# A change to a kernel

A Trainium2 kernel in Tile. Each change is traced through the code before it is run; then its result is given, and at the end why.

## The inputs

From the reference program:

~~~python
D_MODEL = 1024
BATCH = 1
SEQ = 512
DEPTH = 1
NORM_EPS = 1e-6
PLE_DIM = 256
RW_HEADS = 8
RW_HEAD_DIM = 64
RW_WIDTH = RW_HEADS * RW_HEAD_DIM
RW_DECAY_LORA = 64
RW_ICLR_LORA = 64
RW_GATE_LORA = 128
RW_GN_EPS = 64e-5
RW_COLS = 3 * RW_WIDTH + 2 * RW_DECAY_LORA + 2 * RW_ICLR_LORA + RW_GATE_LORA
MLA_HEADS = 8
MLA_NOPE_DIM = 64
MLA_ROPE_DIM = 32
MLA_V_DIM = 64
MLA_QK_DIM = MLA_NOPE_DIM + MLA_ROPE_DIM
MLA_Q_RANK = 256
MLA_KV_RANK = 128
MLA_COLS = MLA_Q_RANK + MLA_KV_RANK + MLA_ROPE_DIM
MLA_WIDTH = MLA_HEADS * MLA_V_DIM
ROPE_THETA = 10000.0
Q_BLOCK = 128
N_BRANCHES = 2
GATE_COLS = N_BRANCHES * D_MODEL
IN_COLS = RW_COLS + MLA_COLS + GATE_COLS
PEER_HEADS = 8
PEER_N_KEYS = 128
PEER_N_EXPERTS = PEER_N_KEYS * PEER_N_KEYS
PEER_TOPK = 16
PEER_QUERY_DIM = 256
PEER_HALF = PEER_QUERY_DIM // 2
TOKEN_BLOCK = 128
kernel_name = 'hybrid_rwkv7_mla_peer_block'
~~~

The reference program's inputs, by name, type and shape:

~~~text
x: float32 [1, 512, 1024]
p: float32 [1, 1, 512, 256]
positions: int32 [1, 512]
g_mix: float32 [1, 1024]
w_in: float32 [1, 1024, 4384]
rw_mu: float32 [1, 1920]
rw_w0: float32 [1, 2, 512]
rw_w2: float32 [1, 2, 64, 512]
rw_a0: float32 [1, 2, 512]
rw_a2: float32 [1, 2, 64, 512]
rw_g2: float32 [1, 128, 512]
rw_k_k: float32 [1, 512]
rw_k_a: float32 [1, 512]
rw_r_k: float32 [1, 512]
rw_gn_w: float32 [1, 512]
rw_gn_b: float32 [1, 512]
mla_g_qa: float32 [1, 256]
mla_w_qup: float32 [1, 256, 768]
mla_g_kva: float32 [1, 128]
mla_w_kvup: float32 [1, 128, 1024]
w_br_rwkv: float32 [1, 512, 1024]
w_br_mla: float32 [1, 512, 1024]
w_out: float32 [1, 1024, 1024]
g_ffn: float32 [1, 1024]
peer_w_q: float32 [1, 1024, 2048]
peer_sub_keys: float32 [1, 8, 2, 128, 128]
peer_u: float32 [1, 16384, 1024]
peer_v: float32 [1, 16384, 1024]
g_ple: float32 [1, 1024]
w_ple_gate: float32 [1, 1024, 1024]
w_ple_proj: float32 [1, 256, 1024]
g_final: float32 [1024]
~~~

## The kernel

This version passes the check below. Parts that the changes do not touch are left out, as marked.

~~~python
import itertools
import math
import numpy as np
import concourse.bass as bass
import concourse.tile as tile
from concourse import mybir
import concourse._compat as _compat
def _quiet(msg, *args, **kwargs):
    pass
_compat.warn_once_per_call_stack = _quiet
_compat.log.warn_once_per_call_stack = _quiet
F32 = mybir.dt.float32
F32R = mybir.dt.float32r
F16 = mybir.dt.float16
I32 = mybir.dt.int32
U32 = mybir.dt.uint32
AF = mybir.ActivationFunctionType
OP = mybir.AluOpType
AX = mybir.AxisListType
PSUM = bass.MemoryType.PSUM
DRAM = bass.MemoryType.DRAM
T, D = 512, 1024
NEXP = 16384
C0 = math.exp(-0.5)
_VEC = [("g_mix", 8), ("mu", 15), ("w0", 8), ("a0", 8), ("k_k", 4), ("k_a", 4), ("r_k", 4),
# ... lines 26 to 30 left out
NVEC = _o
def host_layout(x, p, positions, g_mix, w_in, rw_mu, rw_w0, rw_w2, rw_a0, rw_a2, rw_g2,
# ... lines 33 to 36 left out
    A = {}
# ... lines 38 to 47 left out
    vec = {"g_mix": cols(g_mix[0]), "mu": cols(rw_mu[0]), "w0": cols(rw_w0[0].reshape(-1)),
# ... lines 49 to 51 left out
           "inv": np.tile(inv, 8)[:, None]}
# ... lines 53 to 72 left out
    A["w_pg"] = c(w_ple_gate[0].reshape(8, 128, 1024))
    A["w_pp"] = c(w_ple_proj[0].reshape(2, 128, 1024))
    A["g_ple"] = c(g_ple)
    A["g_fin"] = c(g_final.reshape(1, 1024))
# ... lines 77 to 79 left out
def drive(main, fill):
    for need in main:
        while need > 0:
            got = next(fill, None)
            if got is None:
                break
            need -= got
def phase1(nc, tc, A, dbg):
    s = K()
    pool = tc.alloc_tile_pool
    s.const = const = pool(name="const", bufs=1)
    s.W = W = pool(name="w", bufs=2)
    s.WX, s.nw = None, 0
    vec = const.tile([128, NVEC], F32, name="vec")
    nc.sync.dma_start(vec, A["vecs"])
    s.V = V = lambda n, i: vec[:, VOFF[n] + i:VOFF[n] + i + 1]
    def wload(src, pl=None):
        raw = (pl or s.W).tile([128, 8, 128], F32, name="wraw", bufs=RAWB if pl else 3)
        nc.sync.dma_start(raw, src)
        s.nw += 1
        pl = pl or (s.WX if s.WX and s.nw % 3 == 0 else s.W)
        hi = pl.tile([128, 8, 128], F32R, name="whi")
        lo = pl.tile([128, 8, 128], F32R, name="wlo")
        nc.scalar.activation(hi, raw, AF.Copy)
        nc.vector.tensor_sub(lo, raw, hi.bitcast(F32))
        return hi, lo
    s.wload = wload
    def mm3(out, hi, lo, xh, xl, ks):
        n = len(ks)
        for i, (kw, kx) in enumerate(ks):
            nc.tensor.matmul(out, hi[:, kw], xh[:, kx], start=(i == 0), stop=False)
            nc.tensor.matmul(out, hi[:, kw], xl[:, kx], start=False, stop=False)
            nc.tensor.matmul(out, lo[:, kw], xh[:, kx], start=False, stop=(i == n - 1))
    s.mm3 = mm3
    def split(hi, lo, src):
        nc.scalar.activation(hi, src, AF.Copy)
        nc.vector.tensor_sub(lo, src, hi.bitcast(F32))
    s.split = split
    ones = const.tile([128, 128], F32, name="ones")
    nc.vector.memset(ones, 1.0)
    it = const.tile([128, 128], I32, name="it")
    nc.gpsimd.iota(it, pattern=[[1, 128]], base=0, channel_multiplier=-1)
    itf = const.tile([128, 128], F32, name="itf")
    nc.vector.tensor_copy(itf, it)
    s.ident = ident = const.tile([128, 128], F32, name="ident")
    nc.vector.tensor_scalar(ident, itf, 0.0, None, op0=OP.is_equal)
    mask = const.tile([128, 2, 64], F32, name="mask")
# ... lines 127 to 130 left out
    head2 = const.tile([128, 2], F32, name="head2")
    same = const.tile([128, 128], F32, name="same")
# ... lines 133 to 138 left out
    same64 = const.tile([128, 128], F32, name="same64")
# ... lines 140 to 142 left out
    def mm_tile(shape=(128, 512), tag="mm"):
        return (ppc if tag in "cu" else pp).tile(list(shape), F32, name=tag, tag=tag, bufs=1 if tag == "u" else None)
    s.mm_tile = mm_tile
    def col_sums(ps, sq, ind, first, last):
        for tb in range(4):
            nc.tensor.matmul(ps[:, tb], sq[:, tb * 128:tb * 128 + 128], ind, start=first and tb == 0,
                             stop=last and tb == 3)
    def rsqrt(dst, src, scale, eps, pl, tag):
        sh = list(src.shape)
        m = pl.tile(sh, F32, name=tag + "m", tag=tag + "m", bufs=2)
        r = pl.tile(sh, F32, name=tag + "r", tag=tag + "r", bufs=2)
        t = pl.tile(sh, F32, name=tag + "t", tag=tag + "t", bufs=2)
        nc.vector.tensor_scalar(m, src, scale, eps, op0=OP.mult, op1=OP.add)
        nc.scalar.activation(r, m, AF.Sqrt)
        nc.vector.reciprocal(r, r)
        nc.vector.tensor_mul(t, r, r)
        nc.vector.tensor_mul(t, t, m)
        nc.vector.tensor_scalar(t, t, -0.5, 1.5, op0=OP.mult, op1=OP.add)
        nc.vector.tensor_mul(dst, r, t)
    s.rsqrt = rsqrt
    def spread(ps, r, k, pl=None, tag="spr"):
        if k > 1:
            w = pl.tile([128, 4, k, 128 // k], F32, name="spr", tag=tag)
            nc.vector.tensor_copy(w, r[:, :, :, None].to_broadcast([128, 4, k, 128 // k]))
        for tb in range(4):
            lhs = r[:, tb].to_broadcast([128, 128]) if k == 1 else w[:, tb].rearrange("p k c -> p (k c)")
            nc.tensor.matmul(ps[:, tb * 128:tb * 128 + 128], lhs, ident, start=True, stop=True)
    s.BIG = XN = pool(name="xn", bufs=1, side="right")
    xh = XN.tile([128, 8, T], F32R, name="xh")
    xl = XN.tile([128, 8, T], F32R, name="xl")
    def norm_sum(ps, x, c, pl):
        sq = pl.tile([128, T], F32, name="sq")
        nc.scalar.activation(sq, x, AF.Square)
        col_sums(ps, sq, ones[:, 0:1], c == 0, c == 7)
    def norm_split(ps, src, gname, h, l, pl, keep=None):
        r = pl.tile([128, 4, 1], F32, name="rs")
        rsqrt(r, ps, 1.0 / D, 1e-6, pl, "ns")
        pr = s.mm_tile()
        spread(pr, r, 1)
        for c in range(8):
            xn = pl.tile([128, T], F32, name="xnt")
            nc.vector.scalar_tensor_tensor(xn, src[:, c], V(gname, c), pr, op0=OP.mult, op1=OP.mult)
            split(h[:, c], l[:, c], xn)
            if keep:
                keep(c, xn)
    s.norm_split = norm_split
    X0 = pool(name="x0", bufs=2)
    xT = X0.tile([128, 8, T], F32, name="xT", bufs=1)
    for c in range(8):
        nc.sync.dma_start(xT[:, c], A["xT"][:, c])
    ps = mm_tile((128, 4, 1))
# ... lines 194 to 197 left out
    def uchunk(oc, tag="mm"):
        hi, lo = wload(A["w_in"][oc])
        ps = mm_tile(tag=tag)
        mm3(ps, hi, lo, xh, xl, [(k, k) for k in range(8)])
        return ps
    UNS = 5200
    s.gdram = gdram = pool(name="gd", bufs=1, space=DRAM)
    gates_d = gdram.tile([16, 128, T], F32, name="gates_d")
    pk_d = gdram.tile([8, 128, 4096], F32, name="pk_d")
    v_d = gdram.tile([128, 8, 8, 64], F32, name="v_d")
    x_d = gdram.tile([128, 2, 32, 32], F32, name="x_d")
    xt_d = gdram.tile([128, 32, 32], F32, name="xt_d")
    MU = pool(name="mu", bufs=2)
    cqn = MU.tile([128, 3, T], F32, name="cqn", bufs=1)
    krs = MU.tile([64, T], F32, name="krs", bufs=1)
    R = pool(name="rw", bufs=1)
    WC = R.tile([128, 2, 4, 8], F32, name="wc")
    bonus = R.tile([128, 4, T], F32, name="bonus")
    lg = R.tile([128, T], F32, name="lg")
    Oa = R.tile([128, 4, T], F32, name="Oa")
    def prep():
        P = pool(name="prep", bufs=2)
        lw = P.tile([128, T], F32, name="lw", bufs=1)
        la = P.tile([128, T], F32, name="la", bufs=1)
        omu = P.tile([128, 15], F32, name="omu", bufs=1)
        hmu = P.tile([128, 15], F32, name="hmu", bufs=1)
# ... lines 224 to 226 left out
        oka = P.tile([128, 4], F32, name="oka", bufs=1)
        nc.vector.tensor_scalar(oka, vec[:, VOFF["k_a"]:VOFF["k_a"] + 4], -1.0, 1.0, op0=OP.mult, op1=OP.add)
        w2 = P.tile([128, 512], F32, name="w2", bufs=1)
        nc.gpsimd.dma_start(w2, A["w2"])
        a2 = P.tile([128, 512], F32, name="a2", bufs=1)
        nc.gpsimd.dma_start(a2, A["a2"])
        upad = [P.tile([128, T + 2], F32, name=f"upad{i}", bufs=1) for i in range(2)]
# ... lines 234 to 237 left out
        def shifted(oc, dst):
            ps = uchunk(oc)
            u = upad[cnt[0] % 2]
            cnt[0] += 1
            nc.scalar.activation(u[:, 1:T + 1], ps, AF.Copy, scale=hmu[:, oc:oc + 1])
            t = P.tile([128, T], F32, name="sht")
            nc.vector.tensor_add(t, u[:, 0:T], u[:, 2:T + 2])
            nc.vector.scalar_tensor_tensor(dst, ps, omu[:, oc:oc + 1], t, op0=OP.mult, op1=OP.add)
        reset = P.tile([128, 8, 64], F32, name="reset", bufs=1)
# ... lines 247 to 250 left out
        B = {}
        def new(name, key, shape=(128, T), bufs=2):
            B[key] = P.tile(list(shape), F32, name=name, bufs=bufs)
            return B[key]
        def u_k(c):
            kS = new("kS", ("k", c))
            kk = new("kk", ("kk", c))
            shifted(4 + c, kS)
            nc.scalar.mul(kk, kS, V("k_k", c))
            sq = P.tile([128, T], F32, name="sht")
            nc.scalar.activation(sq, kk, AF.Square)
            B["sq", c] = sq
        def k_norm(c):
# ... lines 264 to 266 left out
            n2 = P.tile([128, 4, 2], F32, name="n2")
            rn = P.tile([128, 4, 2], F32, name="rn")
            tn = P.tile([128, 4, 2], F32, name="tn")
# ... lines 270 to 281 left out
        def u_r(c):
            shifted(c, new("rS", ("r", c)))
        def u_v(c):
            shifted(8 + c, new("vS", ("v", c)))
        def w_a(c, d):
# ... lines 287 to 289 left out
            sg = P.tile([128, T], F32, name="sg", bufs=1)
# ... lines 291 to 295 left out
            L = P.tile([128, T], F32, name="L", bufs=1)
            nc.vector.tensor_tensor_scan(L, reset.rearrange("p c t -> p (c t)"), sg, 0.0, op0=OP.mult, op1=OP.add)
            E = new("E", ("E", c, d), (128, 8, 65))
# ... lines 299 to 303 left out
        def abkr(c, d):
            bi, ki = (0, 1) if d == 0 else (1, 0)
            BK = new("bk", ("bk", c, d), (128, 8, 2, 64))
            AR = new("ar", ("ar", c, d), (128, 8, 2, 64))
# ... lines 308 to 310 left out
            nb = P.tile([128, T], F32, name="nb", bufs=1)
# ... lines 312 to 314 left out
            kd = P.tile([128, T], F32, name="kd", bufs=1)
# ... lines 316 to 325 left out
        def gram(c, d):
            AR = B["ar", c, d]
            BKf = B["bk", c, d].rearrange("p c a t -> p c (a t)")
            for q in range(2):
                sl = slice(q * 64, q * 64 + 64)
                gm = P.tile([128, 8, 128], F32, name="gm")
# ... lines 332 to 342 left out
        def bkt_(c, d):
            BKf = B["bk", c, d].rearrange("p c a t -> p c (a t)")
            bkt = P.tile([128, 8, 128], F32, name="bkt", bufs=1)
            for half in range(2):
                pt = mm_tile((128, 4, 128), tag="c")
                for i in range(4):
                    nc.tensor.transpose(pt[:, i], BKf[:, half * 4 + i], ident)
                nc.scalar.activation(bkt[:, half * 4:half * 4 + 4], pt, AF.Copy)
            o = 2048 + (d * 4 + c) * 128
            nc.gpsimd.dma_start(pk_d[:, :, o:o + 128].rearrange("k s t -> s k t"), bkt)
        def v_t(c):
            vS = B["v", c]
            vRS = P.tile([128, 8, 2, 64], F32, name="vRS", bufs=1)
            nc.vector.tensor_copy(vRS[:, :, 0], vS[:, ::-1].rearrange("p (c t) -> p c t", t=64))
            nc.gpsimd.tensor_copy(vRS[:, :, 1], vS.rearrange("p (c t) -> p c t", t=64))
            vtok = P.tile([128, 8, 128], F32, name="vtok", bufs=1)
# ... lines 359 to 365 left out
            t = P.tile([128, T], F32, name="sht")
# ... lines 367 to 402 left out
    def inverse():
        UX = CH.tile([128, 2, 2, 32, 32], F32, name="UX", bufs=1)
        U, X = UX[:, 0], UX[:, 1]
        tmp = CH.tile([128, 2, 256], F32, name="xtmp", tag="sw", bufs=1)
# ... lines 407 to 421 left out
        XTt = CH.tile([128, 32, 32], F32, name="XTt", tag="yv")
# ... lines 423 to 425 left out
    def others():
# ... lines 427 to 432 left out
        for i in range(3):
            sq = MU.tile([128, T], F32, name="gt")
            nc.scalar.activation(sq, cqn[:, i], AF.Square, scale=1.0 / 16 if i < 2 else 1.0 / math.sqrt(128.0))
            col_sums(pss[:, i // 2], sq, ones[:, 0:1], i == 0, i == 2)
        rs = MU.tile([128, 2, 4, 1], F32, name="rs")
        rsqrt(rs, pss, 1.0, 1e-6, MU, "mr")
        ps = uchunk(18, "s")
# ... lines 440 to 447 left out
    def gates(i0, i1):
        for i in range(i0, i1):
            ps = uchunk(19 + i, "s")
            gt = MU.tile([128, T], F32, name="gt")
            nc.scalar.activation(gt, ps, AF.Sigmoid)
            nc.sync.dma_start(gates_d[i], gt)
            yield UNS
    YM = pool(name="ym", bufs=1, side="right")
    ymla = YM.tile([128, 4, T], F32, name="ymla")
    oth = itertools.chain(others(), gates(0, NG))
    drive(prep(), oth)
    for _ in oth:
        pass
    CH = pool(name="ch", bufs=2)
    M = pool(name="mla", bufs=2, side="right")
    def chain():
        xtv = xt_d.rearrange("(d h c) r k -> d h c r k", d=2, h=8)
        xv = x_d.rearrange("(d h c) b r k -> d c b r h k", d=2, h=8)
        XS = [CH.tile([128, 8, 64], F32, name=f"Xs{i}", bufs=1) for i in range(2)]
        for x in XS:
            nc.gpsimd.memset(x, 0.0)
        S = CH.tile([128, 8, 64], F32, name="S")
        nc.vector.memset(S, 0.0)
        wc = CH.tile([128, 4, 2, 8], F32, name="wcd", bufs=1)
# ... lines 472 to 475 left out
        L = {}
        def load(cc):
            pk = s.BIG.tile([128, 4096], F32, name="pk", tag="xh" if cc % 2 == 0 else "xl")
            nc.gpsimd.dma_start(pk, pk_d[cc])
            yv = CH.tile([128, 2, 8, 64], F32, name="yv")
            nc.gpsimd.dma_start(yv[64:128, 0], v_d[64:128, cc])
            nc.gpsimd.dma_start(yv[0:64, 1], v_d[0:64, cc])
            Xt = CH.tile([128, 8, 32], F32, name="Xt")
            for d in range(2):
                nc.gpsimd.dma_start(Xt[d * 64:d * 64 + 32], xtv[d, :, cc].rearrange("h r k -> r h k"))
                for b in range(2):
                    r0 = d * 64 + b * 32
                    nc.sync.dma_start(XS[cc % 2][r0:r0 + 32, :, b * 32:b * 32 + 32], xv[d, cc, b])
            L[cc] = (pk[:, 0:2048].rearrange("p (d h t) -> p d h t", d=2, h=8),
                     pk[:, 2048:3072].rearrange("p (d c t) -> p d c t", d=2, c=4),
                     pk[:, 3072:4096].rearrange("p (h a t) -> p h a t", h=8, a=2), yv, Xt)
        def pre1(cc):
# ... lines 493 to 498 left out
            ax = CH.tile([128, 8, 32], F32, name="ax")
# ... lines 500 to 505 left out
            zv = CH.tile([128, 8, 64], F32, name="zv")
            nc.scalar.activation(zv, pzv, AF.Copy)
            L[cc] += (ax, zv)
        def pre2(cc):
            ax = L[cc][5]
            px = mm_tile((128, 8, 32), tag="c")
            Xs = XS[cc % 2]
            for h in range(8):
                for o in (0, 64):
                    nc.tensor.matmul(px[o:o + 32, h], ax[o + 32:o + 64, h], Xs[o + 32:o + 64, h, 32:64],
                                     start=True, stop=True)
            for o in (0, 64):
                nc.vector.tensor_copy(Xs[o:o + 32, :, 32:64], px[o:o + 32])
# ... lines 519 to 525 left out
        for cc in range(8):
# ... lines 527 to 529 left out
            else:
# ... lines 531 to 534 left out
                z = CH.tile([128, 8, 64], F32, name="z")
# ... lines 536 to 543 left out
            if cc < 7:
                sw = CH.tile([128, 8, 64], F32, name="sw", bufs=1)
# ... lines 546 to 548 left out
            if cc < 7:
# ... lines 550 to 555 left out
                Sn = CH.tile([128, 8, 64], F32, name="S")
# ... lines 557 to 578 left out
            if cc < 7:
                S = Sn
        if dbg:
            nc.sync.dma_start(dbg["oa"], Oa)
        g2 = CH.tile([128, 512], F32, name="g2", tag="sw", bufs=1)
        nc.gpsimd.dma_start(g2, A["g2"])
        yield 2000
        for c in range(4):
# ... lines 587 to 589 left out
            sq = CH.tile([128, T], F32, name="gsq", tag="zv")
# ... lines 591 to 595 left out
            for c in (c - 1, c):
                ps = mm_tile((128, 4, 2), tag="c")
                col_sums(ps, L["sq", c], head2, True, True)
                rstd = CH.tile([128, 4, 2], F32, name="rstd")
# ... lines 600 to 612 left out
    def attn():
        wkv = M.tile([128, 2, 512], F32, name="wkv", bufs=1)
        nc.sync.dma_start(wkv, A["wkv"])
        posi = M.tile([128, T], I32, name="posi", tag="qh")
        nc.sync.dma_start(posi, A["pos"].to_broadcast([128, T]))
        ang = M.tile([128, T], F32, name="ang", tag="kh")
        nc.vector.tensor_copy(ang, posi)
        nc.vector.tensor_scalar(ang, ang, V("inv", 0), None, op0=OP.mult)
        nn = M.tile([128, T], F32, name="nn", tag="rt", bufs=1)
# ... lines 622 to 629 left out
        cosT = M.tile([128, T], F32, name="cosT", bufs=1)
        sinT = M.tile([128, T], F32, name="sinT", bufs=1)
# ... lines 632 to 635 left out
        sgn = M.tile([128, 1], F32, name="sgn", bufs=1)
        pid = M.tile([128, 1], I32, name="pid", bufs=1)
# ... lines 638 to 642 left out
        krt = M.tile([128, T], F32, name="krt", bufs=1)
        kr2 = M.tile([128, T], F32, name="kr2", tag="rt", bufs=1)
# ... lines 645 to 647 left out
        vt = M.tile([128, 4, 512], F32, name="vt", bufs=1)
# ... lines 649 to 653 left out
        YT = {}
        sc_ = 96.0 ** -0.5
        QK, EU = {}, {}
        def proj(h):
            wq = M.tile([128, 2, 128], F32, name="wq")
# ... lines 659 to 662 left out
            qh = M.tile([128, T], F32, name="qh")
            kh = M.tile([128, T], F32, name="kh")
            rt = M.tile([128, T], F32, name="rt", bufs=1)
# ... lines 666 to 674 left out
        def score(n):
            h, qb = divmod(n, 4)
            qh, kh = QK[h]
            ps = mm_tile(tag="s")
            nc.tensor.matmul(ps, qh[0:96, qb * 128:qb * 128 + 128], kh[0:96], start=True, stop=True)
            mx = M.tile([128, 4], F32, name="mx", bufs=6)
            nc.vector.tensor_reduce(mx[:, 0:1], ps, axis=AX.X, op=OP.max)
            nc.vector.tensor_scalar(mx[:, 1:2], mx[:, 0:1], -sc_, None, op0=OP.mult)
            e = M.tile([128, T], F32, name="e", bufs=EB)
            nc.scalar.activation(e, ps, AF.Exp, scale=sc_, bias=mx[:, 1:2], accum_out=mx[:, 2:3])
            nc.vector.reciprocal(mx[:, 3:4], mx[:, 2:3])
            EU[n] = e, mx
        def trans(n):
            e, mx = EU[n]
            pt = mm_tile((128, 4, 128), tag="mm")
            for kb in range(4):
                nc.tensor.transpose(pt[:, kb], e[:, kb * 128:kb * 128 + 128], ident)
            eT = M.tile([128, 4, 128], F32, name="eT", bufs=EB)
            if n % 2:
                nc.scalar.activation(eT, pt, AF.Copy)
            else:
                nc.vector.tensor_copy(eT, pt)
            EU[n] = eT, mx
        def pv(n):
# ... lines 699 to 703 left out
            if n % 8 == 0:
                YT[h // 2] = M.tile([128, 4, 128], F32, name="yt")
# ... lines 706 to 732 left out
    for _ in rest:
        pass
    M.release()
    def wbr(b):
        for j in range(4):
            hi, lo = wload(A["w_br"][b * 4 + j])
            for o in range(2):
                oc = j * 2 + o
                ps = mm_tile(tag="mm")
                mm3(ps, hi, lo, yh, yl, [(o * 4 + k, k) for k in range(4)])
                gt = HM.tile([128, T], F32, name="gt")
                nc.gpsimd.dma_start(gt, gates_d[b * 8 + oc])
                yield oc, ps, gt
    HM = pool(name="hm", bufs=2, side="right")
    mp = HM.tile([128, 8, T], F32, name="mp", bufs=1)
    yh = HM.tile([128, 4, T], F32R, name="yh", bufs=1)
    yl = HM.tile([128, 4, T], F32R, name="yl", bufs=1)
    for i in range(4):
        split(yh[:, i], yl[:, i], ymla[:, i])
    for oc, ps, gt in wbr(1):
# ... lines 753 to 755 left out
    s.x1T = x1T = s.BIG.tile([128, 8, T], F32, name="x1T", tag="xl")
    nc.sync.dma_start(x1T, A["xT"])
    H = pool(name="mrg", bufs=2)
    yh = H.tile([128, 4, T], F32R, name="yh", bufs=1)
    yl = H.tile([128, 4, T], F32R, name="yl", bufs=1)
    for i in range(4):
        split(yh[:, i], yl[:, i], Oa[:, i])
    mh = s.BIG.tile([128, 8, T], F32R, name="mh", tag="xh")
    ml = H.tile([128, 8, T], F32R, name="ml", bufs=1)
    for oc, ps, gt in wbr(0):
# ... lines 766 to 769 left out
    for oc in range(8):
        hi, lo = wload(A["w_out"][oc])
        ps = mm_tile()
        mm3(ps, hi, lo, mh, ml, [(k, k) for k in range(8)])
        nc.vector.tensor_add(x1T[:, oc], x1T[:, oc], ps)
        norm_sum(s.nsum, x1T[:, oc], oc, H)
    H.release()
    R.release()
    MU.release()
    HM.release()
    YM.release()
    if dbg:
        nc.sync.dma_start(dbg["x1T"], x1T)
    s.pp = pp
    s.hh = s.BIG.tile([128, 8, T], F32R, name="hh", tag="xh")
    return s
NG = 4
EB = 2
NEG = -3.0e38
GS = 32768.0
NDT = 384
CW, CN = 48, 70
RAWB = 3
PF = 3
ROWS = 3
G0 = 40
LEAD = 5
NA = 4
NS = 84
def phase2(nc, tc, s, A, out, dbg):
    pool = tc.alloc_tile_pool
    V, ident, split = s.V, s.ident, s.split
    BF = mybir.dt.bfloat16
    C2 = pool(name="c2", bufs=1, side="right")
    x1_d = s.gdram.tile([4, 128, D], F32, name="x1_d")
    h2t = C2.tile([128, D], F32, name="h2t")
    gate3 = C2.tile([128, 128], F32, name="gate3")
    e3 = C2.tile([128, 128], I32, name="e3")
    acc = C2.tile([128, D], F32, name="acc")
    pre = C2.tile([128, 128], F32, name="pre")
    def gather(table, hk):
        r = C2.tile([128, D], F32, name="row", bufs=ROWS)
        nc.gpsimd.indirect_dma_start(out=r, out_offset=None, in_=table,
                                     in_offset=bass.IndirectOffsetOnAxis(ap=e3[:, hk:hk + 1], axis=0))
        return r
    def g_unit(u):
        if u < 128:
            r = gather(A["u"], u)
            nc.vector.scalar_tensor_tensor(r, r, 1.0, h2t, op0=OP.mult, op1=OP.mult, accum_out=pre[:, u:u + 1])
            if u == 127:
                nc.scalar.activation(pre, pre, AF.Gelu)
                nc.vector.tensor_mul(pre, pre, gate3)
        elif u < 256:
            u -= 128
            r = gather(A["v"], u)
            if u == 0:
                nc.vector.tensor_scalar(acc, r, pre[:, 0:1], None, op0=OP.mult)
            else:
                nc.vector.scalar_tensor_tensor(acc, r, pre[:, u:u + 1], acc, op0=OP.mult, op1=OP.add)
    HN = pool(name="hn", bufs=1, side="right")
    hh = s.hh
    hl = HN.tile([128, 8, T], F32R, name="hl")
    PA = pool(name="pa", bufs=2, space=PSUM, side="right")
    PB = {"q": pool(name="pq", bufs=2, space=PSUM, side="right")}
    def pb(shape, tag):
        return PB[tag].tile(list(shape), F32, name=tag, tag=tag)
    s.mm_tile = lambda shape=(128, 512): pb(shape, "q")
    N2 = pool(name="n2", bufs=2)
    def keep(c, xn):
        if c % 4 == 0:
            s.pk = pb((128, 512), "q")
        nc.tensor.transpose(s.pk[:, c % 4 * 128:c % 4 * 128 + 128], xn[:, 384:512], ident)
        if c % 4 == 3:
            nc.scalar.activation(h2t[:, (c - 3) * 128:(c + 1) * 128], s.pk, AF.Copy)
    s.norm_split(s.nsum, s.x1T, "g_ffn", hh, hl, N2, keep)
    for tb in range(4):
        xt = N2.tile([128, D], F32, name="x1t")
        for half in range(2):
# ... lines 848 to 852 left out
    N2.release()
    s.pp.release()
    PB["g"] = pool(name="pg", bufs=4, space=PSUM)
    s.WX = pool(name="wx", bufs=1)
    GA = pool(name="ga", bufs=NA)
    RT = pool(name="rt", bufs=2)
    sv = RT.tile([128, 4, 16, 16], F32, name="sv", bufs=1)
    si = RT.tile([128, 4, 16, 16], U32, name="si", bufs=1)
    pT = [RT.tile([128, NDT], F16, name=f"pT{i}", bufs=1) for i in range(4)]
    io8 = RT.tile([128, 128, 8], F16, name="io8", bufs=1)
    nc.gpsimd.iota(io8, pattern=[[1, 128], [0, 8]], base=0, channel_multiplier=0, allow_small_or_imprecise_dtypes=True)
    io16 = RT.tile([128, 16, 16, 8], BF, name="io16", bufs=1)
    nc.gpsimd.iota(io16, pattern=[[1, 16], [0, 128]], base=0, channel_multiplier=0, allow_small_or_imprecise_dtypes=True)
    cands = [RT.tile([128, 8, CN], F32, name=f"cand{i}", bufs=1) for i in range(2)]
    for x in cands:
        nc.gpsimd.memset(x, NEG)
    def acts():
        for i in range(128):
            hi, lo = s.wload(A["uT"][i])
            pa = PA.tile([128, NDT], F32, name="pa")
# ... lines 873 to 877 left out
            ga = GA.tile([128, 12, 32], F32, name="gs", bufs=2) if spill else GA.tile([128, 12, 32], F32, name="ga")
# ... lines 879 to 883 left out
    GAT = []
    act = acts()
    s.gd = s.gdram.tile([12, 128, 128, 32], F32, name="gd")
    ga_d = s.gdram.tile([NS, 128, 12, 32], F32, name="ga_d")
    def routing():
        RW = pool(name="rw", bufs=2)
        sk = RW.tile([128, 16, 128], F32, name="sk", bufs=1)
        nc.sync.dma_start(sk, A["skT"])
        q_ = {}
        def scores(hc):
# ... lines 894 to 897 left out
            sc = RW.tile([128, 4, 128], F32, name="sc")
# ... lines 899 to 906 left out
        for hc in range(16):
# ... lines 908 to 910 left out
            qT = RW.tile([128, T], F32, name="qT")
# ... lines 912 to 918 left out
        OH = pool(name="oh", bufs=2)
        def pick(tb):
# ... lines 921 to 928 left out
            top = OH.tile([128, 8, 16], F32, name="top")
            pos = OH.tile([128, 8, 16], U32, name="pos")
# ... lines 931 to 937 left out
            ab = OH.tile([128, 2, 16, 8], BF, name="ab")
            t = OH.tile([128, 4, 128], F32, name="abt", bufs=1)
            u = OH.tile([128, 2, 2, 128], F32, name="abu", bufs=1)
            ti = OH.tile([128, 3, 128], U32, name="abi", bufs=1)
# ... lines 942 to 958 left out
            ij = OH.tile([128, 2, 16, 8], F32, name="ij")
            for c in range(2):
                lst = OH.tile([128, 16, 8], BF, name="lst")
                nc.vector.tensor_copy(lst, si[:, tb].rearrange("p (h c) k -> p c k h", c=2)[:, c])
                oh = OH.tile([128, 16, 16, 8], BF, name="ohr", bufs=1)
# ... lines 964 to 968 left out
            ge = OH.tile([128, 8, 16], F32, name="ge")
            zs = OH.tile([128, 8], F32, name="zs")
# ... lines 971 to 974 left out
            gt = (gate3 if tb == 3 else OH.tile([128, 128], F32, name="gtk")).rearrange("p (k h) -> p k h", h=8)
# ... lines 976 to 978 left out
        def group(b):
            st = OH.tile([128, 128, 32], F32, name="st")
            for t8 in range(4):
                t0 = b * 32 + t8 * 8
                sh = [128, 128, 8]
                oj, oi, oh, ol = (OH.tile(sh, F16, name=n) for n in ("oj", "oi", "ohi", "olo"))
# ... lines 985 to 999 left out
        ei, ej, _ = pick(3)
        nc.vector.scalar_tensor_tensor(e3, ei, 128.0, ej, op0=OP.mult, op1=OP.add)
        for tb in range(3):
# ... lines 1003 to 1017 left out
    def limited():
        for x in act:
            yield x
            if len(GAT) >= NA + NS:
                return
    lim = limited()
    drive(routing(), lim)
    for _ in lim:
# ... lines 1026 to 1029 left out
    PO = pool(name="po", bufs=1, space=PSUM)
    x1t = s.x1T.rearrange("p c t -> p (c t)").rearrange("p (b d) -> p b d", b=4)
    nc.sync.dma_start(x1t, x1_d.rearrange("b p d -> p b d"))
    po = [PO.tile([128, 2, 512], F32, name=f"po{i}") for i in range(3)]
    E = pool(name="ex", bufs=2)
    def rms(x, name, pl):
        sq = pl.tile([128, D], F32, name="sq", bufs=1)
        ss = pl.tile([128, 1], F32, name=name + "s")
        r = pl.tile([128, 1], F32, name=name + "q")
        nc.scalar.activation(sq, x, AF.Square, accum_out=ss)
        s.rsqrt(r, ss, 1.0 / D, 1e-6, pl, name)
        return r
    def final(tbs, F, z, tr):
        n = len(tbs) * 128
        gp = F.tile([128, D], F32, name="gp", bufs=1)
        nc.sync.dma_start(gp, A["g_ple"].to_broadcast([128, D]))
        gf = F.tile([128, D], F32, name="gf", bufs=1)
        nc.sync.dma_start(gf, A["g_fin"].to_broadcast([128, D]))
        praw = F.tile([128, 2, n], F32, name="praw", bufs=1)
        nc.sync.dma_start(praw, A["pT"][:, :, tbs[0] * 128:tbs[0] * 128 + n])
        ph = F.tile([128, 2, n], F32R, name="ph", bufs=1)
        pl = F.tile([128, 2, n], F32R, name="pl", bufs=1)
        split(ph, pl, praw)
        xh = F.tile([128, 8, n], F32R, name="xgh", bufs=1)
        xl = F.tile([128, 8, n], F32R, name="xgl", bufs=1)
        for j, tb in enumerate(tbs):
            x2 = x1t[:, tb]
            r = rms(x2, "fa", F)
            xg = F.tile([128, D], F32, name="xg")
            nc.vector.scalar_tensor_tensor(xg, x2, r, gp, op0=OP.mult, op1=OP.mult)
            for half in range(2):
                pt = tr()
                for i in range(4):
                    k = half * 4 + i
                    nc.tensor.transpose(pt[:, i * 128:i * 128 + 128], xg[:, k * 128:k * 128 + 128], ident)
                ks = slice(half * 4, half * 4 + 4)
                pt = pt.rearrange("p (k t) -> p k t", k=4)
                split(xh[:, ks, j * 128:j * 128 + 128], xl[:, ks, j * 128:j * 128 + 128], pt)
            yield 0
        zt = [[z(j, half) for half in range(2)] for j in range(len(tbs))]
        flat = lambda x: x.rearrange("p k c -> p (k c)")
        for k in range(8):
            wh, wl = s.wload(A["w_pg"][k].rearrange("p (k c) -> p k c", k=8))
            for j in range(len(tbs)):
                js = slice(j * 128, j * 128 + 128)
                for x, w in ((xh, wh), (xh, wl), (xl, wh)):
                    for half in range(2):
                        nc.tensor.matmul(zt[j][half], x[:, k, js], flat(w)[:, half * 512:half * 512 + 512],
                                         start=(k == 0 and x is xh and w is wh), stop=(k == 7 and x is xl))
            yield 0
        wp = [s.wload(A["w_pp"][k].rearrange("p (k c) -> p k c", k=8)) for k in range(2)]
        for j, tb in enumerate(tbs):
            js = slice(j * 128, j * 128 + 128)
            x3 = F.tile([128, D], F32, name="x3")
            for half in range(2):
                hs = slice(half * 512, half * 512 + 512)
                sg = F.tile([128, 512], F32, name="sg")
                nc.scalar.activation(sg, zt[j][half], AF.Sigmoid)
                pq = tr() if len(tbs) > 1 else zt[j][half]
                for k in range(2):
                    wh, wl = wp[k]
                    nc.tensor.matmul(pq, ph[:, k, js], flat(wh)[:, hs], start=(k == 0), stop=False)
                    nc.tensor.matmul(pq, ph[:, k, js], flat(wl)[:, hs], start=False, stop=False)
                    nc.tensor.matmul(pq, pl[:, k, js], flat(wh)[:, hs], start=False, stop=(k == 1))
                nc.vector.tensor_mul(sg, sg, pq)
                nc.vector.tensor_add(x3[:, hs], x1t[:, tb, hs], sg)
            r = rms(x3, "fb", F)
            nc.vector.scalar_tensor_tensor(x3, x3, r, gf, op0=OP.mult, op1=OP.mult)
            nc.gpsimd.dma_start(out[0, tb * 128:tb * 128 + 128], x3)
            yield 0
    NL = 120
    nu = 0
    last = None
    group4 = lambda a, b: [list(range(i, i + 4)) for i in range(a, b, 4)]
    order, fresh, wait = group4(0, NA), group4(NA + NS, 128), group4(NA, NA + NS)
    nf, nw = len(fresh), (NL - NA) // 4 - len(fresh)
    for k in range(nf + nw):
        order.append(fresh.pop(0) if (nf - len(fresh)) * (nf + nw) <= k * nf else wait.pop(0))
    order = sum(order + wait, [])
    G4 = {}
    def load(n):
        if n >= 128:
            return
        i = order[n]
        if i % 4 == 0:
            g4 = G4[i // 4] = E.tile([128, 12, 4, 32], F32, name="g4", bufs=3)
            nc.sync.dma_start(g4.rearrange("p b i t -> p b (i t)"),
                              s.gd[:, :, i:i + 4].rearrange("b j i t -> j b (i t)"))
        if NA <= i < NA + NS:
            GAT[i] = E.tile([128, 12, 32], F32, name="gl", bufs=PF + 1)
            nc.sync.dma_start(GAT[i], ga_d[i - NA])
    for n in range(PF):
        load(n)
    for n, i in enumerate(order):
        if n == NL:
# ... lines 1125 to 1127 left out
            F3 = pool(name="f3", bufs=1, side="right")
            nc.vector.tensor_add(x1t[:, 3], x1t[:, 3], acc)
            last = final([3], F3, lambda j, h: PA.tile([128, 512], F32, name="pa"),
                         lambda: PA.tile([128, 512], F32, name="pa"))
        if last:
            next(last, None)
# ... lines 1134 to 1139 left out
        wh = E.tile([128, NDT], F32R, name="wh")
        wl = E.tile([128, NDT], F32R, name="wl")
        split(wh, wl, ga.rearrange("p b t -> p (b t)"))
        vh, vl = s.wload(A["v"][i * 128:i * 128 + 128].rearrange("p (k c) -> p k c", k=8), E)
        vh = vh.rearrange("p k c -> p (k c)")
        vl = vl.rearrange("p k c -> p (k c)")
        for tb in range(3):
            ts = slice(tb * 128, tb * 128 + 128)
            for w, v in ((wh, vh), (wh, vl), (wl, vh)):
                for half in range(2):
                    hs = slice(half * 512, half * 512 + 512)
                    nc.tensor.matmul(po[tb][:, half], w[:, ts], v[:, hs],
                                     start=(n == 0 and w is wh and v is vh), stop=(n == 127 and w is wl))
# ... lines 1153 to 1155 left out
    for _ in last:
        pass
# ... lines 1158 to 1161 left out
    s.WX = None
    F = pool(name="fin", bufs=2)
    for tb in range(3):
        for half in range(2):
            xs = x1t[:, tb, half * 512:half * 512 + 512]
            nc.vector.tensor_add(xs, xs, po[tb][:, half])
    if dbg:
        nc.sync.dma_start(dbg["x2"].rearrange("(b p) d -> p b d", p=128), x1t)
    for _ in final([0, 1, 2], F, lambda j, h: po[j][:, h], lambda: PA.tile([128, 512], F32, name="pa")):
        pass
    F.release()
# ... lines 1173 to 1179 left out
def kernel(**inputs):
# ... lines 1181 to 1184 left out
    A = {n: nc.dram_tensor("in_" + n, a.shape, mybir.dt.from_np(a.dtype), kind="ExternalInput").ap()
         for n, a in arrays.items()}
    out = nc.dram_tensor("out_0", (1, T, D), F32, kind="ExternalOutput").ap()
# ... lines 1188 to 1193 left out
~~~

## The check

Each version is built for the chip and then run in the instruction-level simulator with its race detector on. The run must end, and the outputs must be finite and agree with the reference within bounds. A version can fail by a data race, a semaphore race, a deadlock, NaN or inf, wrong values, a read of memory that it has not written, or a refusal by the build. The simulator fills memory that was never written with NaN and refuses most reads of bytes that still belong to an earlier tile. Tile gives a tile its slot at its first write; tiles of one tag take their slots in the order in which the code first writes them, while other ready work may be reordered; a deadlock over slots is found when the kernel is built. The race detector takes semaphore waits and drains, with what follows from them, as order. Queue order serves between TensorE's matmuls and transposes, except in the row-tile case below; on another engine it does not order a compute instruction's write after an earlier compute instruction's read, whatever the distance. It also counts as data races, when nothing orders them, two engines on one PSUM bank and 32-partition quadrant, reads included; two matmuls from different row tiles of one tiling mode into one bank and quadrant; and two Pool instructions in which different Q7 cores both read or both write the same 16 partitions, the cores being counted from each operand's start partition. A wait on an engine's compute instruction covers its earlier compute instructions. Most reads of SBUF or PSUM bytes last written under another tensor's name are refused, padding included.

## Change 1, to the kernel above

~~~diff
--- before.py
+++ after.py
@@ -70,7 +70,7 @@
     A["uT"] = c(peer_u[0].reshape(128, 128, 8, 128).transpose(0, 3, 2, 1))
     A["u"] = c(peer_u[0])
     A["v"] = c(peer_v[0])
-    A["w_pg"] = c(w_ple_gate[0].reshape(8, 128, 1024))
+    A["w_pg"] = c(w_ple_gate[0].reshape(4, 2, 128, 2, 512).transpose(3, 0, 2, 1, 4).reshape(8, 128, 1024))
     A["w_pp"] = c(w_ple_proj[0].reshape(2, 128, 1024))
     A["g_ple"] = c(g_ple)
     A["g_fin"] = c(g_final.reshape(1, 1024))
@@ -89,17 +89,17 @@
     pool = tc.alloc_tile_pool
     s.const = const = pool(name="const", bufs=1)
     s.W = W = pool(name="w", bufs=2)
-    s.WX, s.nw = None, 0
+    s.WX, s.E, s.nw = None, 0, 0
     vec = const.tile([128, NVEC], F32, name="vec")
     nc.sync.dma_start(vec, A["vecs"])
     s.V = V = lambda n, i: vec[:, VOFF[n] + i:VOFF[n] + i + 1]
-    def wload(src, pl=None):
-        raw = (pl or s.W).tile([128, 8, 128], F32, name="wraw", bufs=RAWB if pl else 3)
+    def wload(src, pl=None, row=False):
+        raw = (pl if pl is s.E else s.W).tile([128, 8, 128], F32, name="wraw", bufs=RAWB if pl is s.E else 3)
         nc.sync.dma_start(raw, src)
         s.nw += 1
         pl = pl or (s.WX if s.WX and s.nw % 3 == 0 else s.W)
-        hi = pl.tile([128, 8, 128], F32R, name="whi")
-        lo = pl.tile([128, 8, 128], F32R, name="wlo")
+        hi = pl.tile([128, 8, 128], F32R, name="whi", **(dict(tag="row", bufs=ROWS) if row else {}))
+        lo = pl.tile([128, 8, 128], F32R, name="wlo", **(dict(tag="row", bufs=ROWS) if row else {}))
         nc.scalar.activation(hi, raw, AF.Copy)
         nc.vector.tensor_sub(lo, raw, hi.bitcast(F32))
         return hi, lo
@@ -755,6 +755,13 @@
     ppc.release()
     s.x1T = x1T = s.BIG.tile([128, 8, T], F32, name="x1T", tag="xl")
     nc.sync.dma_start(x1T, A["xT"])
+    PL = pool(name="ple", bufs=2)
+    praw = W.tile([128, 8, 128], F32, name="wraw", bufs=3)
+    nc.sync.dma_start(praw, A["pT"].rearrange("p a (b t) -> p (a b) t", t=128))
+    plh = PL.tile([128, 8, 128], F32R, name="ph", bufs=1)
+    pll = PL.tile([128, 8, 128], F32R, name="pl", bufs=1)
+    split(plh, pll, praw)
+    pw = [wload(A["w_pp"][k].rearrange("p (k c) -> p k c", k=8), PL) for k in range(2)]
     H = pool(name="mrg", bufs=2)
     yh = H.tile([128, 4, T], F32R, name="yh", bufs=1)
     yl = H.tile([128, 4, T], F32R, name="yl", bufs=1)
@@ -774,10 +781,23 @@
         nc.vector.tensor_add(x1T[:, oc], x1T[:, oc], ps)
         norm_sum(s.nsum, x1T[:, oc], oc, H)
     H.release()
-    R.release()
-    MU.release()
     HM.release()
     YM.release()
+    s.pp_d = gdram.tile([4, 128, D], F32, name="pp_d")
+    flat = lambda x: x.rearrange("p k c -> p (k c)")
+    for tb in range(4):
+        for half in range(2):
+            ps = mm_tile()
+            hs = slice(half * 512, half * 512 + 512)
+            for k in range(2):
+                (wh, wl), kt = pw[k], k * 4 + tb
+                nc.tensor.matmul(ps, plh[:, kt], flat(wh)[:, hs], start=(k == 0), stop=False)
+                nc.tensor.matmul(ps, plh[:, kt], flat(wl)[:, hs], start=False, stop=False)
+                nc.tensor.matmul(ps, pll[:, kt], flat(wh)[:, hs], start=False, stop=(k == 1))
+            st = PL.tile([128, T], F32, name="pst")
+            nc.scalar.activation(st, ps, AF.Copy)
+            nc.gpsimd.dma_start(s.pp_d[tb, :, hs], st)
+    s.left = [PL, R, MU]
     if dbg:
         nc.sync.dma_start(dbg["x1T"], x1T)
     s.pp = pp
@@ -850,7 +870,8 @@
                 nc.tensor.transpose(pt[:, i * 128:i * 128 + 128], s.x1T[:, half * 4 + i, tb * 128:tb * 128 + 128], ident)
             nc.scalar.activation(xt[:, half * 512:half * 512 + 512], pt, AF.Copy)
         nc.gpsimd.dma_start(x1_d[tb], xt)
-    N2.release()
+    for x in [N2] + s.left:
+        x.release()
     s.pp.release()
     PB["g"] = pool(name="pg", bufs=4, space=PSUM)
     s.WX = pool(name="wx", bufs=1)
@@ -1031,75 +1052,74 @@
     x1t = s.x1T.rearrange("p c t -> p (c t)").rearrange("p (b d) -> p b d", b=4)
     nc.sync.dma_start(x1t, x1_d.rearrange("b p d -> p b d"))
     po = [PO.tile([128, 2, 512], F32, name=f"po{i}") for i in range(3)]
-    E = pool(name="ex", bufs=2)
-    def rms(x, name, pl):
-        sq = pl.tile([128, D], F32, name="sq", bufs=1)
-        ss = pl.tile([128, 1], F32, name=name + "s")
-        r = pl.tile([128, 1], F32, name=name + "q")
-        nc.scalar.activation(sq, x, AF.Square, accum_out=ss)
-        s.rsqrt(r, ss, 1.0 / D, 1e-6, pl, name)
-        return r
-    def final(tbs, F, z, tr):
-        n = len(tbs) * 128
-        gp = F.tile([128, D], F32, name="gp", bufs=1)
-        nc.sync.dma_start(gp, A["g_ple"].to_broadcast([128, D]))
-        gf = F.tile([128, D], F32, name="gf", bufs=1)
-        nc.sync.dma_start(gf, A["g_fin"].to_broadcast([128, D]))
-        praw = F.tile([128, 2, n], F32, name="praw", bufs=1)
-        nc.sync.dma_start(praw, A["pT"][:, :, tbs[0] * 128:tbs[0] * 128 + n])
-        ph = F.tile([128, 2, n], F32R, name="ph", bufs=1)
-        pl = F.tile([128, 2, n], F32R, name="pl", bufs=1)
-        split(ph, pl, praw)
-        xh = F.tile([128, 8, n], F32R, name="xgh", bufs=1)
-        xl = F.tile([128, 8, n], F32R, name="xgl", bufs=1)
-        for j, tb in enumerate(tbs):
-            x2 = x1t[:, tb]
-            r = rms(x2, "fa", F)
-            xg = F.tile([128, D], F32, name="xg")
-            nc.vector.scalar_tensor_tensor(xg, x2, r, gp, op0=OP.mult, op1=OP.mult)
-            for half in range(2):
-                pt = tr()
-                for i in range(4):
-                    k = half * 4 + i
-                    nc.tensor.transpose(pt[:, i * 128:i * 128 + 128], xg[:, k * 128:k * 128 + 128], ident)
-                ks = slice(half * 4, half * 4 + 4)
-                pt = pt.rearrange("p (k t) -> p k t", k=4)
-                split(xh[:, ks, j * 128:j * 128 + 128], xl[:, ks, j * 128:j * 128 + 128], pt)
+    s.E = E = pool(name="ex", bufs=2)
+    flat = lambda x: x.rearrange("p k c -> p (k c)")
+    tr = lambda: PA.tile([128, 512], F32, name="pa")
+    def ple_in(tb, xh, xl):
+        x2 = x1t[:, tb]
+        ss = F3.tile([128, 1], F32, name="ss")
+        r = F3.tile([128, 1], F32, name="r")
+        nc.scalar.activation(sq, x2, AF.Square, accum_out=ss)
+        s.rsqrt(r, ss, 1.0 / D, 1e-6, F3, "fa")
+        xg = F3.tile([128, D], F32, name="xg")
+        nc.vector.scalar_tensor_tensor(xg, x2, r, gp, op0=OP.mult, op1=OP.mult)
+        for half in range(2):
+            pt = tr()
+            for i in range(4):
+                k = half * 4 + i
+                nc.tensor.transpose(pt[:, i * 128:i * 128 + 128], xg[:, k * 128:k * 128 + 128], ident)
+            ks = slice(half * 4, half * 4 + 4)
+            split(xh[:, ks], xl[:, ks], pt.rearrange("p (k t) -> p k t", k=4))
+    def ple_mm(xs, z):
+        for half in range(2):
+            zt = [z(j, half) for j in range(len(xs))]
+            for kp in range(4):
+                wh, wl = s.wload(A["w_pg"][half * 4 + kp].rearrange("p (k c) -> p k c", k=8))
+                for (xh, xl), zj in zip(xs, zt):
+                    for k in range(2):
+                        ws = slice(k * 512, k * 512 + 512)
+                        for x, w in ((xh, wh), (xh, wl), (xl, wh)):
+                            nc.tensor.matmul(zj, x[:, kp * 2 + k], flat(w)[:, ws],
+                                             start=(kp + k == 0 and x is xh and w is wh), stop=(kp + k == 4 and x is xl))
+                yield half, zt
+    def ple_out(tb, half, z, st):
+        if half == 0:
+            st["p"] = F3.tile([128, D], F32, name="ppt")
+            nc.gpsimd.dma_start(st["p"], s.pp_d[tb])
+            st["ss"] = F3.tile([128, 2], F32, name="fs")
+        hs = slice(half * 512, half * 512 + 512)
+        x3, ss = x1t[:, tb, hs], st["ss"]
+        sg = F3.tile([128, 512], F32, name="sg")
+        nc.scalar.activation(sg, z, AF.Sigmoid)
+        nc.vector.tensor_mul(sg, sg, st["p"][:, hs])
+        nc.vector.tensor_add(x3, x3, sg)
+        nc.scalar.activation(sg, x3, AF.Square, accum_out=ss[:, half:half + 1])
+        m, r, t = (F3.tile([128, 1], F32, name="f" + n) for n in "mrt")
+        if half == 0:
+            nc.vector.tensor_scalar(m, ss[:, 0:1], 1.0 / D, 1e-6, op0=OP.mult, op1=OP.add)
+            st["m"] = m
+            return
+        nc.vector.scalar_tensor_tensor(m, ss[:, 1:2], 1.0 / D, st["m"], op0=OP.mult, op1=OP.add)
+        nc.scalar.activation(r, m, AF.Sqrt)
+        nc.vector.reciprocal(r, r)
+        nc.vector.tensor_mul(t, r, r)
+        nc.vector.tensor_mul(t, t, m)
+        nc.vector.tensor_scalar(t, t, -0.5, 1.5, op0=OP.mult, op1=OP.add)
+        nc.vector.tensor_mul(r, r, t)
+        for h in range(2):
+            hs = slice(h * 512, h * 512 + 512)
+            nc.vector.scalar_tensor_tensor(x1t[:, tb, hs], x1t[:, tb, hs], r, gf[:, hs], op0=OP.mult, op1=OP.mult)
+            (nc.gpsimd, nc.sync)[h].dma_start(out[0, tb * 128:tb * 128 + 128, hs], x1t[:, tb, hs])
+    def ple(tbs, xs, z):
+        sts = [{} for _ in tbs]
+        for n, (half, zt) in enumerate(ple_mm(xs, z)):
+            if n % 4 == 3:
+                for tb, zj, st in zip(tbs, zt, sts):
+                    ple_out(tb, half, zj, st)
             yield 0
-        zt = [[z(j, half) for half in range(2)] for j in range(len(tbs))]
-        flat = lambda x: x.rearrange("p k c -> p (k c)")
-        for k in range(8):
-            wh, wl = s.wload(A["w_pg"][k].rearrange("p (k c) -> p k c", k=8))
-            for j in range(len(tbs)):
-                js = slice(j * 128, j * 128 + 128)
-                for x, w in ((xh, wh), (xh, wl), (xl, wh)):
-                    for half in range(2):
-                        nc.tensor.matmul(zt[j][half], x[:, k, js], flat(w)[:, half * 512:half * 512 + 512],
-                                         start=(k == 0 and x is xh and w is wh), stop=(k == 7 and x is xl))
-            yield 0
-        wp = [s.wload(A["w_pp"][k].rearrange("p (k c) -> p k c", k=8)) for k in range(2)]
-        for j, tb in enumerate(tbs):
-            js = slice(j * 128, j * 128 + 128)
-            x3 = F.tile([128, D], F32, name="x3")
-            for half in range(2):
-                hs = slice(half * 512, half * 512 + 512)
-                sg = F.tile([128, 512], F32, name="sg")
-                nc.scalar.activation(sg, zt[j][half], AF.Sigmoid)
-                pq = tr() if len(tbs) > 1 else zt[j][half]
-                for k in range(2):
-                    wh, wl = wp[k]
-                    nc.tensor.matmul(pq, ph[:, k, js], flat(wh)[:, hs], start=(k == 0), stop=False)
-                    nc.tensor.matmul(pq, ph[:, k, js], flat(wl)[:, hs], start=False, stop=False)
-                    nc.tensor.matmul(pq, pl[:, k, js], flat(wh)[:, hs], start=False, stop=(k == 1))
-                nc.vector.tensor_mul(sg, sg, pq)
-                nc.vector.tensor_add(x3[:, hs], x1t[:, tb, hs], sg)
-            r = rms(x3, "fb", F)
-            nc.vector.scalar_tensor_tensor(x3, x3, r, gf, op0=OP.mult, op1=OP.mult)
-            nc.gpsimd.dma_start(out[0, tb * 128:tb * 128 + 128], x3)
-            yield 0
-    NL = 120
+    NL, LT = 116, 4
     nu = 0
-    last = None
+    last, G = None, []
     group4 = lambda a, b: [list(range(i, i + 4)) for i in range(a, b, 4)]
     order, fresh, wait = group4(0, NA), group4(NA + NS, 128), group4(NA, NA + NS)
     nf, nw = len(fresh), (NL - NA) // 4 - len(fresh)
@@ -1125,51 +1145,65 @@
             while len(GAT) < 128:
                 next(act)
             HN.release()
-            F3 = pool(name="f3", bufs=1, side="right")
+            F3 = pool(name="f3", bufs=2, side="right")
+            gp = F3.tile([128, D], F32, name="gp", bufs=1)
+            nc.sync.dma_start(gp, A["g_ple"].to_broadcast([128, D]))
+            gf = F3.tile([128, D], F32, name="gf", bufs=1)
+            nc.sync.dma_start(gf, A["g_fin"].to_broadcast([128, D]))
+            sq = C2.tile([128, D], F32, name="sq", tag="row", bufs=ROWS)
+            XG = s.BIG.tile([128, 4, 8, 128], F32R, name="xg4", tag="xh")
+            XF = F3.tile([128, 2, 8, 128], F32R, name="xg2", bufs=1)
+            xs = [(XG[:, 2], XG[:, 3]), (XF[:, 0], XF[:, 1]), (XG[:, 0], XG[:, 1])]
             nc.vector.tensor_add(x1t[:, 3], x1t[:, 3], acc)
-            last = final([3], F3, lambda j, h: PA.tile([128, 512], F32, name="pa"),
-                         lambda: PA.tile([128, 512], F32, name="pa"))
-        if last:
-            next(last, None)
+            ple_in(3, *xs[2])
+            last = ple([3], xs[2:], lambda j, h: tr())
+        if last and n > NL:
+            for _ in range(2):
+                next(last, None)
         load(n + PF)
         ready = max([NA + NS] + [j + 1 for j in order[:n + LEAD] if j >= NA + NS])
         while len(GAT) < ready:
             next(act)
         ga = GAT[i]
         nc.vector.tensor_mul(ga, ga, G4[i // 4][:, :, i % 4])
-        wh = E.tile([128, NDT], F32R, name="wh")
-        wl = E.tile([128, NDT], F32R, name="wl")
+        wh = E.tile([128, NDT], F32R, name="wh", bufs=LT)
+        wl = E.tile([128, NDT], F32R, name="wl", bufs=LT)
         split(wh, wl, ga.rearrange("p b t -> p (b t)"))
-        vh, vl = s.wload(A["v"][i * 128:i * 128 + 128].rearrange("p (k c) -> p k c", k=8), E)
-        vh = vh.rearrange("p k c -> p (k c)")
-        vl = vl.rearrange("p k c -> p (k c)")
+        pl = E
+        if n == 126:
+            pl = s.WX
+        elif n == 127:
+            pl = C2
+        vh, vl = s.wload(A["v"][i * 128:i * 128 + 128].rearrange("p (k c) -> p k c", k=8), pl, pl is C2)
+        G.append((n, wh, wl, flat(vh), flat(vl)))
+        if 128 - LT <= n < 127:
+            continue
         for tb in range(3):
             ts = slice(tb * 128, tb * 128 + 128)
-            for w, v in ((wh, vh), (wh, vl), (wl, vh)):
+            for m, wh, wl, vh, vl in G:
+                for w, v in ((wh, vh), (wh, vl), (wl, vh)):
+                    for half in range(2):
+                        hs = slice(half * 512, half * 512 + 512)
+                        nc.tensor.matmul(po[tb][:, half], w[:, ts], v[:, hs],
+                                         start=(m == 0 and w is wh and v is vh), stop=(m == 127 and w is wl))
+            if n == 127:
                 for half in range(2):
-                    hs = slice(half * 512, half * 512 + 512)
-                    nc.tensor.matmul(po[tb][:, half], w[:, ts], v[:, hs],
-                                     start=(n == 0 and w is wh and v is vh), stop=(n == 127 and w is wl))
+                    x2 = x1t[:, tb, half * 512:half * 512 + 512]
+                    nc.vector.tensor_add(x2, x2, po[tb][:, half])
+                ple_in(tb, *xs[tb])
+        G.clear()
         while nu < min(256, G0 + n * (256 - G0) // (NL - 2)):
             g_unit(nu)
             nu += 1
-    for _ in last:
-        pass
+    if dbg:
+        nc.sync.dma_start(dbg["x2"].rearrange("(b p) d -> p b d", p=128), x1t)
+    for tbs in ([0, 1], [2]):
+        for _ in ple(tbs, [xs[tb] for tb in tbs], lambda j, h: po[tbs[j]][:, h]):
+            pass
     F3.release()
     E.release()
     GA.release()
     s.WX.release()
-    s.WX = None
-    F = pool(name="fin", bufs=2)
-    for tb in range(3):
-        for half in range(2):
-            xs = x1t[:, tb, half * 512:half * 512 + 512]
-            nc.vector.tensor_add(xs, xs, po[tb][:, half])
-    if dbg:
-        nc.sync.dma_start(dbg["x2"].rearrange("(b p) d -> p b d", p=128), x1t)
-    for _ in final([0, 1, 2], F, lambda j, h: po[j][:, h], lambda: PA.tile([128, 512], F32, name="pa")):
-        pass
-    F.release()
     PO.release()
     PA.release()
     C2.release()
~~~

### Trace

1. Hunks in order.
- `A["w_pg"]`: new host layout, indexed [half*4+kp][p][k*512+c].
- `wload`: adds `s.E = 0` and `row`; `raw` comes from `pl` only if `pl is s.E`; `row` puts hi/lo in tag "row".
- New pool `PL` (left side), `praw` in W tag "wraw", `plh`, `pll`, two `pw` loads into PL.
- Releases of R and MU deferred; the PLE projection goes through "mm" PSUM tiles to DRAM `pp_d`; `s.left`.
- phase2 releases N2, PL, R, MU.
- `final` replaced by `ple_in`, `ple_mm`, `ple_out`, `ple`; NL=116, LT=4.
- F3 gets bufs=2, `gp`, `gf`, `XF`; `sq` in "row"; `XG` in BIG tag "xh"; `wh`/`wl` bufs=4; last four v loads batched; tail reworked.

2. Weight layout. Source row is kp*256 + k*128 + p, column half*512 + c. `transpose(3, 0, 2, 1, 4)` gives (half, kp, p, k, c). `ple_mm` pairs `x[:, kp * 2 + k]` with `flat(w)[:, ws]`, where ws = k*512. These match. `start` fires at kp=k=0; `kp + k == 4` holds only at kp=3, k=1, with `x is xl` last. Each `zj` is one bank of 512 fp32.

3. Projection. `A["pT"]` was indexed as [128, 2, 512]; the rearrange gives chunk a*4+b, and `kt = k * 4 + tb` matches it. The rearrange merges a and b in DRAM; the pT layout line is left out. `pw` takes two "whi" and two "wlo" slots of PL (bufs=2), both held until the new loop, with no third load. `pw`'s `raw` goes to W with bufs=3, since PL is not `s.E`; `split` releases each raw. `pp_d` is written per half and read in `ple_out` under the same name.

4. Pool order. Left pools open in the order MU, R, CH, PL, H. The release of CH is in lines 753 to 755, which are left out. H is released first, then N2, PL, R, MU, which is last in, first out. PL per partition: ph 4 + pl 4 + whi 8 + wlo 8 + pst 4 = 28 KiB. During the merge: W 28, BIG 32, MU about 13, R about 19, YM 8, HM 36, H 32 plus `sq`, PL 28, const about 3, giving about 199 KiB. `sq` in H adds 4 KiB, giving about 203. The Trainium skill, "SBUF — State Buffer", gives about 208 KiB usable. MU in bytes: cqn 6144, krs 2048, gt 4096, plus small tiles; R: bonus 8192, lg 2048, Oa 8192, wc 256. The left-out lines and these rough sizes leave the total inexact, so a refusal for space stays possible but unproven. At the start of phase2: W 28, BIG 32, MU+R+PL 60, C2 21, HN 16, N2 about 12, const 3, about 172 KiB, which fits.

5. Schedule with NL=116. `nf` = (128-88)/4 = 10; `nw` = 112//4 - 10 = 18 of 21 waiting groups; the last three groups (12 items) follow, so order[116:] is all spilled. `g_unit` bound: 40 + n*216//114. At n=113 it is 254, at n=114 it is 256. All gathers and `acc` finish in code order before n=116. All fresh items sit before position 116, so `act` is finished and `hh` is no longer read; `XG` can take the single "xh" slot (16 KiB, same size).

6. Is the "row" tag overfilled? `sq` takes one slot at n=116 and is rewritten by every `ple_in`, up to tb=2 at n=127. At n=127, `pl is C2` adds hi and lo in "row". That makes three live tiles against ROWS=3, and the gather rows are done. All are 4096 bytes. It fits exactly.

7. Are the four batched v loads all resident? 128-LT = 124, so n=124, 125 and 126 `continue`. n=124 and 125 use E "whi"/"wlo" (bufs=2), n=126 uses WX (bufs=1), n=127 uses C2. `wh`/`wl` have 4 slots for 124 to 127. n=123's tiles are consumed at n=123. WX "whi" is also used by every third `ple_mm` load. `last` is stepped twice at n=117 to 120, which covers all 8 yields, including `ple_out` at counts 3 and 7; the second step at n=120 runs the count-7 body before its yield. No `ple_mm` load falls between n=126 and the G matmuls. The tail's loads into WX wait on those matmuls, which depend on nothing later.

8. Skipped iterations still call `load(n + PF)`, which returns for n+3 ≥ 128. "gl" has 4 slots and is freed by `split` on each trip. `G` at n=127 holds m=124 to 127, and `stop` fires at m=127 with `w is wl`. The inner loop rebinds `wh, wl, vh, vl`, so the identity tests compare the right objects. `start` at m=0 clears each half's own bank.

9. PSUM "pa" tag (bufs=2). `ple_in(3)` uses two `pt` tiles, freed by `split`. `ple([3])` takes one `tr()` for half 0, read by the sigmoid at count 3, then a second for half 1. `act` is finished, so nothing else asks for the tag. At n=127 `ple_in` uses it again. `split` reads `pt` from ScalarE and then VectorE, and the second waits on `hi`, which orders them on the bank.

10. `xs` reuse. `xs[2]` = XG[:,0:2] serves tb=3 first, read by matmuls up to n=120, then is rewritten by `ple_in(2)` at n=127; Tile tracks that write-after-read. `xs[0]` and `xs[1]` are written fully (both halves of `ks`) before the tail. The tail writes `po[tb][:, h]` with `start` after the `tensor_add` has read it, on the same tile.

11. Tail slots in F3 (bufs=2). For tbs [0, 1]: "ppt" and "fs" hold two live tiles each, which fits. Now "fm": `m, r, t = (F3.tile(... name="f" + n) ...)`. At half 0, tb 0 writes m_a and tb 1 writes m_b, both kept as `st["m"]`. At half 1, tb 0 creates m_c and runs `scalar_tensor_tensor(m, ss[:, 1:2], 1.0 / D, st["m"], ...)`, which writes m_c while reading m_a. m_c needs a slot at this write. The two slots hold m_a and m_b. m_a is released only after this same instruction; m_b only after tb 1's half-1 instruction, which writes m_d, first written after m_c by tag order and needing a slot too. Neither slot can be freed. For tb=3 and tbs [2] only two "fm" tiles are live, so those pass. "fr" and "ft" tiles made at half 0 are never written and take no slot.

12. Remaining places. The norm is ss0/D + eps + ss1/D, which is correct. The in-place scaling of `x1t` is followed by DMAs from SBUF on gpsimd and sync with no cast. `sg` is rewritten by Square after `tensor_add` read it, a dependency Tile tracks. No explicit semaphores are removed with `final`.

13. Weighing. The "fm" slot cycle of step 11 is certain on every schedule and is found at build. A space refusal (step 4) is possible but not shown. The forecast is a deadlock over slots.

Verdict before the run: it deadlocks (chance of passing: 6 in 100).

### Result

The version deadlocked.

~~~text
DeadlockException: Deadlock detected!
Tile fm_18364 (needed by I-18367, InstTensorScalarPtr from kernel.py::1102) is waiting for a slot of tag 'fm' (without tag= or offset=, a tile's tag is its name) of pool 'f3' (bufs=2); all of that tag's slots are held by fm_18271, fm_18283.
Tile fs_18447 (needed by I-18452, InstActivation from kernel.py::1096) is waiting for a slot of tag 'fs' (without tag= or offset=, a tile's tag is its name) of pool 'f3' (bufs=2); all of that tag's slots are held by fs_18265, fs_18277.
If the tiles on a line above must be live at the same time, raise bufs= for their tag or give some of them another tag.
  line 1222, in kernel: with tile.TileContext(nc, schedule_with_timeline_sim=True) as tc:
~~~

## Trying a fix

Step 11 found it: `fm_18271` and `fm_18283` are blocks 0 and 1's `st["m"]`; `fm_18364` is block 0's half-1 `m`. The `fs` line follows: `fs_18447`, block 2's, waits behind both stalled blocks. Updating `st["m"]` in place needs no third slot and no space.

~~~diff
--- before.py
+++ after.py
@@ -1095,10 +1095,11 @@
         nc.vector.tensor_add(x3, x3, sg)
         nc.scalar.activation(sg, x3, AF.Square, accum_out=ss[:, half:half + 1])
-        m, r, t = (F3.tile([128, 1], F32, name="f" + n) for n in "mrt")
         if half == 0:
-            nc.vector.tensor_scalar(m, ss[:, 0:1], 1.0 / D, 1e-6, op0=OP.mult, op1=OP.add)
-            st["m"] = m
+            st["m"] = F3.tile([128, 1], F32, name="fm")
+            nc.vector.tensor_scalar(st["m"], ss[:, 0:1], 1.0 / D, 1e-6, op0=OP.mult, op1=OP.add)
             return
-        nc.vector.scalar_tensor_tensor(m, ss[:, 1:2], 1.0 / D, st["m"], op0=OP.mult, op1=OP.add)
+        m = st["m"]
+        r, t = (F3.tile([128, 1], F32, name="f" + n) for n in "rt")
+        nc.vector.scalar_tensor_tensor(m, ss[:, 1:2], 1.0 / D, m, op0=OP.mult, op1=OP.add)
         nc.scalar.activation(r, m, AF.Sqrt)
         nc.vector.reciprocal(r, r)
~~~

Each block now owns one `fm` tile through both halves, so blocks 0 and 1 fill two slots and block 2 takes one after block 0 ends; `fs` and `ppt` follow the same pattern. The sum is elementwise, so writing over its input is safe, as `acc` already shows. No space is added. The remaining risk is a fault hidden behind the deadlock, such as one in the tail's order. None is visible, so passing is likely. Chance of passing: 83 in 100.

The patched version passed the check.

The run confirms that reusing `st["m"]` ends the wait on both tags and that the check finds no second fault behind it; the patched version was not run on a chip. The patch cures the fault: it gives up nothing of the change and adds no buffer. It also drops the unwritten half-0 `r` and `t`. One place to mend remains: with `dbg` set, `dbg["x2"]` is stored after block 3's `x1t` already holds its final output.

## Why change 1 failed

The rule that decides is the check's own: a tile gets its slot at its first write, and tiles of one tag are first written in code order. A tile that is read by the instruction making that first write cannot free a slot for it. Before the change, `s.rsqrt` made and used `m`, `r` and `t` within one call, so no block held one while another block's was made.

On a chip. The build stops while the instructions are being ordered, so no program exists and nothing reaches a chip.

The trace in hindsight. Step 11 decided it, by the real cause. It did not foresee the secondary 'fs' wait. Step 4's space doubt rested on left-out lines and rough sizes; the patched version, with the same buffers, passes, so the space suffices. That pass also bears out the left-out pT layout of step 3 and the release of CH in step 4. Step 3 is wrong that `split` releases each raw: `split` reads only `praw`, and the raws of `pw` are read by the activation and `tensor_sub` inside `wload`. Step 7's "every third `ple_mm` load" holds only in the tail. `s.nw` counts every `wload`, and each trip from n=117 to 120 makes two `ple_mm` loads and one load from `A["v"]`, so there either every second `ple_mm` load goes to WX or none does. Neither slip touches the verdict.

To carry over. When a helper keeps a tile across calls (`st["m"]`) and a later instruction reads it while writing a new tile of the same tag, count the kept tiles over all interleaved blocks plus the new one against that tag's bufs.
